# A change to a kernel

A Trainium2 kernel in Tile. Each change is traced through the code before it is run; then its result is given, and at the end why.

## The inputs

From the reference program:

~~~python
D_MODEL = 1024
BATCH = 1
SEQ = 1024
DEPTH = 1
CHUNK = 64
N_MIXERS = 2
SB_HEADS = 16
SB_HEAD_DIM = D_MODEL // SB_HEADS
Q_BLOCK = 128
LRU_WIDTH = D_MODEL
LRU_BLOCKS = 16
LRU_BLOCK_W = LRU_WIDTH // LRU_BLOCKS
LRU_C = 8.0
CONV_W = 4
D_FF = 2816
NORM_EPS = 1e-6
kernel_name = "macaron_stickbreak_rglru_hybrid"
_drawn_inputs = setup_inputs
def setup_inputs(seed: int = 0) -> dict:
    key = jax.random.key(seed)
    keys = iter(jax.random.split(key, 40))
    def normal(shape, scale):
        return jax.random.normal(next(keys), shape, jnp.float32) * scale
    def gain(n):
        return 1.0 + normal((n,), 0.02)
    def lam_init(n):
        a_c = jax.random.uniform(next(keys), (n,), jnp.float32, 0.9, 0.999)
        a = a_c ** (1.0 / LRU_C)
        return jnp.log(a) - jnp.log1p(-a)
    d, f, w = D_MODEL, D_FF, LRU_WIDTH
    p = {}
    p["x"] = normal((BATCH, SEQ, d), 1.0)
    p["l0_ff1_norm"] = gain(d)
    p["l0_ff1_w_in"] = normal((d, 2 * f), d ** -0.5)
    p["l0_ff1_w_out"] = normal((f, d), f ** -0.5)
    p["l0_mix_norm"] = gain(d)
    p["l0_sb_w_qkv"] = normal((d, 3 * SB_HEADS * SB_HEAD_DIM), d ** -0.5)
    p["l0_sb_q_norm"] = gain(SB_HEAD_DIM)
    p["l0_sb_k_norm"] = gain(SB_HEAD_DIM)
    p["l0_sb_w_o"] = normal((SB_HEADS * SB_HEAD_DIM, d), d ** -0.5)
    p["l0_ff2_norm"] = gain(d)
    p["l0_ff2_w_in"] = normal((d, 2 * f), d ** -0.5)
    p["l0_ff2_w_out"] = normal((f, d), f ** -0.5)
    p["l1_ff1_norm"] = gain(d)
    p["l1_ff1_w_in"] = normal((d, 2 * f), d ** -0.5)
    p["l1_ff1_w_out"] = normal((f, d), f ** -0.5)
    p["l1_mix_norm"] = gain(d)
    p["l1_lru_w_in"] = normal((d, 2 * w), d ** -0.5)
    p["l1_lru_conv_w"] = normal((CONV_W, w), CONV_W ** -0.5)
    p["l1_lru_conv_b"] = normal((w,), 0.01)
    p["l1_lru_w_r"] = normal((LRU_BLOCKS, LRU_BLOCK_W, LRU_BLOCK_W), LRU_BLOCK_W ** -0.5)
    p["l1_lru_b_r"] = normal((w,), 0.01)
    p["l1_lru_w_i"] = normal((LRU_BLOCKS, LRU_BLOCK_W, LRU_BLOCK_W), LRU_BLOCK_W ** -0.5)
    p["l1_lru_b_i"] = normal((w,), 0.01)
    p["l1_lru_lambda"] = lam_init(w)
    p["l1_lru_w_o"] = normal((w, d), w ** -0.5)
    p["l1_ff2_norm"] = gain(d)
    p["l1_ff2_w_in"] = normal((d, 2 * f), d ** -0.5)
    p["l1_ff2_w_out"] = normal((f, d), f ** -0.5)
    return p
def setup_inputs(seed=0):
    import zlib
    import numpy as np
    out = dict(_drawn_inputs(seed))
    spreads = {}
    factors = {'l0_ff1_norm': 5.878,
     'l0_mix_norm': 4.449,
     'l0_sb_q_norm': 8.0,
     'l0_sb_k_norm': 8.0,
     'l0_ff2_norm': 8.0}
    for name, (base, spread) in spreads.items():
        noise = np.random.default_rng([zlib.crc32(name.encode()), seed]).standard_normal(out[name].shape)
        drawn = base * np.exp(spread * noise) if base else spread * noise
        out[name] = __import__('jax').numpy.asarray(drawn.astype(out[name].dtype))
    for name, factor in factors.items():
        out[name] = (out[name] * factor).astype(out[name].dtype)
    return out
~~~

## The kernel

This version passes the check below. Parts that the changes do not touch are left out, as marked.

~~~python
from contextlib import ExitStack, contextmanager, nullcontext
from functools import partial
import concourse.bass as bass
import concourse.tile as tile
from concourse import mybir
from concourse._compat import with_exitstack
from concourse.masks import make_identity
F32 = mybir.dt.float32
F32R = mybir.dt.float32r
I32 = mybir.dt.int32
AF = mybir.ActivationFunctionType
ALU = mybir.AluOpType
AX = mybir.AxisListType
PSUM = bass.MemoryType.PSUM
P = 128
T = 1024
D = 1024
# ... lines 18 to 20 left out
NT = T // P
KD = D // P
NJ = F // P
NP = H // 2
EPS = 1e-6
NHALF = 512
ORDER = (4, 5, 6, 7, 0, 1, 2, 3)
BANKS = {"bz": 3, "bq": 2, "bt": 2, "bo": 1, "ka": 2, "kc": 2, "kb": 4, "ma": 4, "mb": 4}
ON_POOL = {"wo0", "wo1", "wo2"}
PARTS = {"a": 10.0, "b": 14.0, "c": 21.0, "d": 16.0}
PAIR = sum(PARTS.values())
# ... lines 32 to 36 left out
    (("b", 6.0), 4, (0, 7)), (("b", 11.0), 5, (0, 7)), (("c", 3.0), 0, (0, 7)), (("c", 9.0), 1, (0, 7)),
    (("c", 15.0), 6, (0, 8)), (("d", 1.5), 2, (0, 7)), (("d", 5.0), 3, (0, 7)), (("d", 8.5), 4, (7, 8)),
    (("d", 12.5), 5, (7, 8)), (("d", 17.0), 7, (0, 8)),
)
TURN, APPLY = 4.0, 2.3
RAW = 6
RH = 4
H_TILES = 8
# ... lines 45 to 51 stand in the diff
    (5, "ma", True, (((0, 0), -1), ((0, 1), 1))),
    (1, "mb", True, (((0, 0), 1), ((1, 1), 1))),
    (4, "ma", True, (((1, 0), 1),)),
    (3, "mb", True, (((0, 1), 1), ((1, 1), 1))),
    (7, "ma", False, (((0, 0), 1),)),
    (2, "mb", True, (((1, 0), 1), ((1, 1), -1))),
    (6, "ma", True, (((1, 1), 1),)),
)
EARLY_CHUNKS = 3
BY_BLOCK = 3
SOON = 40
ON_POOL_H = {2: (1,), 6: (1, 3, 5)}
LATE = ((4, (0, 1)), (4, (2, 3)))
W_OF = {
    1: ((0, 0), (1, 1), "add"), 2: ((0, 0),), 3: ((0, 1), (1, 1), "subtract"), 4: ((1, 0), (0, 0), "subtract"),
    5: ((1, 1),), 6: ((0, 0), (0, 1), "add"), 7: ((1, 0), (1, 1), "add"),
}
H_OF = {
    1: ((0, 0), (1, 1), "add"), 2: ((0, 1), (1, 1), "add"), 3: ((0, 0),), 4: ((1, 1),), 5: ((0, 0), (1, 0), "add"),
    6: ((0, 1), (0, 0), "subtract"), 7: ((1, 0), (1, 1), "subtract"),
}
PROJECTION = ("wa", "wb", "wc", "wd", "x0", "we", "wf", "wg", "wh", "wi", "wj", "wk", "wl", "x1")
WO_FIRST = ("raw2", "raw3", "raw4", "raw5", "wa", "wd", "wb", "wc")
WO_SECOND = ("we", "wf", "wg", "wh", "wi", "wj", "wk", "wl")
EARLY = ("bq",)
ROUND = ("bq", "bt", "bq", "bt", "bo")
@with_exitstack
def macaron_kernel(ctx, tc, x, g1, w1_in, w1_out, gm, w_qkv, gq, gk, w_o, g2, w2_in, w2_out, out):
    nc = tc.nc
    act, dve, pool_e, pe, sp = nc.scalar, nc.vector, nc.gpsimd, nc.tensor, nc.sync
# ... lines 82 to 87 stand in the diff
    @contextmanager
    def pools(*names, side=None):
        with ExitStack() as s:
            yield {n: s.enter_context(tc.tile_pool(name=n, bufs=2, side=side, reuse_waits="tile")) for n in names}
    psum = []
    @contextmanager
    def banks(name):
        with tc.tile_pool(name=name, bufs=1, space=PSUM, reuse_waits="tile") as p:
            psum.append((p, {}))
            yield
            psum.pop()
    @contextmanager
    def as_at(mark):
        now = tc.cur_priority
        tc.cur_priority = mark
        yield
        tc.cur_priority = now
    @contextmanager
    def sooner(n):
        n = min(n, tc.cur_priority)
        tc.cur_priority -= n
        yield
        tc.cur_priority += n
    def bank(tag):
        p, used = psum[-1]
        if tag not in IN_TURN:
            return p.tile([P, NHALF], F32, name=tag, bufs=BANKS[tag])
        i = used[tag] = (used.get(tag, -1) + 1) % BANKS[tag]
        return p.tile([P, NHALF], F32, name=f"{tag}{i}", bufs=1)
    def lay_banks():
        p, _ = psum[-1]
        for tag, i in (("ma", 0), ("ma", 1), ("mb", 0), ("mb", 1), ("ma", 2), ("ma", 3), ("mb", 2), ("mb", 3)):
            p.tile([P, NHALF], F32, name=f"{tag}{i}", bufs=1)
    def any_bank(tags=ROUND):
        turn[0] += 1
        return bank(tags[turn[0] % len(tags)])
    below = cpool.tile([P, 16], F32, name="below")
    ident = cpool.tile([P, P], F32, name="ident")
# ... lines 126 to 143 stand in the diff
        if y is None:
            y = pool.tile(shape, F32, name="rs_y")
            dve.tensor_scalar(a, ss, inv_n, EPS, op0=ALU.mult, op1=ALU.add)
        else:
            act.activation(a, ss, AF.Copy, scale=inv_n, bias=EPS)
        dve.tensor_scalar(y.bitcast(I32), a.bitcast(I32), -0.5, -550020641.0, op0=ALU.mult, op1=ALU.add)
        for _ in range(3):
            dve.scalar_tensor_tensor(out=u, in0=y, scalar=0.5, in1=a, op0=ALU.mult, op1=ALU.mult)
            dve.tensor_tensor(u, u, y, op=ALU.mult)
            dve.scalar_tensor_tensor(out=y, in0=u, scalar=1.5, in1=y, op0=ALU.subtract, op1=ALU.mult)
        return y
    def root(pool, ss, inv_n):
        n = ss.shape[-1]
        a, y = (pool.tile([P, n], F32, name=f"rs_{i}", bufs=b) for i, b in (("a", 4), ("y", 2)))
# ... lines 158 to 168 stand in the diff
        for i, tb in enumerate(tbs):
            for h in halves:
                junk = pl["hs"].tile([P, NHALF], F32, name="hs", bufs=1)
                act.activation(junk, row(tb, h), AF.Square, accum_out=ss[:, i, h : h + 1])
    def rates(pl, row, tbs, ss=None, pooled=False):
        n = len(tbs)
        if ss is None:
            ss = pl["xs"].tile([P, n, 2], F32, name="ss")
# ... lines 177 to 198 stand in the diff
                pe.transpose(tp[:, k * P : (k + 1) * P], xs[:, (4 * d + k) * P : (4 * d + k + 1) * P], ident)
            dst = (slice(None), slice(4 * d, 4 * d + 4), slice(tb * P, (tb + 1) * P))
            tp = tp.rearrange("p (k c) -> p k c", c=P)
            split(tp, xh[dst], xl[dst])
# ... lines 203 to 224 stand in the diff
        i = place[name] % n
        place[name] += 1
# ... lines 227 to 241 stand in the diff
    def operand_raw(pl, w_out, keep, m, c):
        qs = CHUNKS[c]
        n = len(qs)
        w_q = w_out.rearrange("(q j p) c -> p q j c", j=2, p=P)
        parts = []
        for j, h in W_OF[m][:2]:
            parts.append(raw_tile(pl).rearrange("p (q c) -> p q c", q=2)[:, :n])
            sp.dma_start(parts[-1], w_q[:, qs[0] : qs[0] + n, j, HALVES[h]])
        h = in_turn(pl, "rh", RH, [P, D], F32) if "rh0" in pl else raw_tile(pl)
        parts.append(h.rearrange("p (q c) -> p q c", q=2)[:, :n])
        sp.dma_start(parts[-1], keep[m][c])
        return parts
    def u_tile(pl):
        return in_turn(pl, "u", U_TILES, [P, 4, P], F32R)
    def small(pl, name):
# ... lines 257 to 299 stand in the diff
        def put(q, hb, behind=None):
            c = next(i for i, qs in enumerate(CHUNKS) if q in qs)
            for m in (3, 4, 1, 2, 6, 5, 7):
                of = H_OF[m]
                src = hb[of[0]]
                if len(of) == 3:
                    src = small(pl, "h")
                    if behind is not None:
                        dve.tensor_scalar(src[:, 0:1], behind, 1.0, None, op0=ALU.mult)
                    dve.tensor_tensor(src, hb[of[0]], hb[of[1]], op=getattr(ALU, of[2]))
                sp.dma_start(keep[m][c][:, q - CHUNKS[c][0], :], src)
        parts = []
        for i in (0, 1, 3):
            hi, lo = (pl[f"t{i}{n}"].tile([P, 4, NHALF], F32R, name=f"t{i}{n}", bufs=1) for n in "hl")
            for k in (slice(0, 2), slice(2, 4)):
                split(tl[i][:, k], hi[:, k], lo[:, k])
            parts.append([(hi[:, k], lo[:, k]) for k in range(4)])
# ... lines 317 to 321 left out
        t1, t2, t4 = parts
        t3 = quarter(0, T1)
        def prepare(raw, behind=None):
            a11, a12, a21, a22 = (columns(raw[d], j) for j in range(2) for d in range(2))
            f = {}
            us = {}
            def mix(n, x, y, op):
                f[n] = small(pl, "sf").rearrange("p (k c) -> p k c", c=P)
                if behind is not None:
                    dve.tensor_scalar(f[n][:, 0, 0:1], behind, 1.0, None, op0=ALU.mult)
                dve.tensor_tensor(f[n], x, y, op=op)
# ... lines 333 to 346 left out
        def seven(us, result):
# ... lines 348 to 363 left out
            product(c, us["s4"], b22, False)
            out(0, 1, c, s2)
            product(a, us["s3"], t3, False)
            s3 = copy(a)
            out(1, 1, a, s5)
            b = bank("kb")
            product(b, us["a22"], t4, True)
            out(1, 0, b, s3)
        more = ExitStack()
        pl = pl | more.enter_context(pools("sf", "s", "g", side="right"))
        before = hb
        for q in range(1, NQ):
            gs, hb = {}, {}
            def gate(j, t):
                gs[j, t] = small(pl, "g")
                return gs[j, t]
# ... lines 380 to 386 stand in the diff
                put(0, before, gs[0, 0][:, 0:1])
            for g in gs.values():
                act.activation(g, g, AF.Silu)
            us = prepare(stream(pl, w_in, q, 1), before[1, 1][:, 0:1] if q == 1 else None)
            if q == NQ - 1:
                last()
            seven(us, up)
            for k, h in hb.items():
                pool_e.tensor_tensor(h, h, gs[k], op=ALU.mult)
            put(q, hb)
        more.close()
    def ffn_out(pl, w_out, keep, x_from, ahead, at):
        place["rp"] = 0
        x_sb = [pl[f"x{h}"].tile([P, NT, NHALF], F32, name=f"x{h}", bufs=1) for h in range(2)]
        def room(n):
            i = PLACES[place["rp"] % len(PLACES)]
            place["rp"] += 1
            return pl[f"rp{i}"].tile([P, 2, NHALF], F32R, name="rp", bufs=1)[:, :n]
        def operands(m, c):
# ... lines 406 to 410 left out
            marks = *split(w[0], wh, wl, pool_e), *split(h, hh, hl, pool_e if c in ON_POOL_H.get(m, ()) else dve)
# ... lines 412 to 424 left out
        for m, tag, fresh, goes in SEVEN:
            last = m == SEVEN[-1][0]
            late = m == SEVEN[-2][0]
# ... lines 428 to 435 left out
            def add(ts, cs):
# ... lines 437 to 475 left out
    RAWS = [f"raw{i}" for i in range(RAW)]
    MIXED = [f"tl{i}" for i in (0, 1, 3, 2)]
    SPLIT = [f"t{i}{n}" for i in (0, 1, 3) for n in "hl"]
    def early(pl, w_out, keep, ahead):
        for c in range(EARLY_CHUNKS):
            m = SEVEN[0][0]
            ahead[m, c] = operand_raw(pl, w_out, keep, m, c)
    keep = keeps("k1")
    pending = []
    with pools(*RAWS) as pr:
        ops = {}
        right = ExitStack()
        tl = mixed(right.enter_context(pools(*MIXED, side="right")))
        with banks("ps1"), pools(*STREAM) as pa:
            with pools("x") as px, pools("xs", "hs", side="right") as pl:
                rows_of = {}
                def load_x(tbs):
# ... lines 493 to 519 stand in the diff
        norms = ExitStack()
        pn = norms.enter_context(pools("xs", "hs", side="right"))
        with banks("ps2"), pools(*SECOND) as pl:
            lay_banks()
            gain_m = load_gain(pn, gm)
            half = pn["xs"].tile([P, 4, 2], F32, name="half", bufs=1)
            def at(x_sb, m, where, ops):
                def row(tb, h):
                    return x_sb[h][:, tb, :]
                def store(row, tbs, hs):
                    for tb in tbs:
                        for h in hs:
                            sp.dma_start(x_keep[0][rows(tb), HALVES[h]], row(tb, h))
                def turn_rows(bk, n):
                    for _ in range(n):
                        pending.pop(0)(bk)
# ... lines 536 to 540 left out
                elif (m, where) == (2, 3):
                    late.append(rates(pn, row, (6, 7), pooled=True))
                elif (m, where) == (6, 0):
                    pending.extend(norm(pn, row, (6, 7), gain_m, r=late.pop(), behind=ops[4][2][3]))
                elif m == 2 and str(where).startswith("end"):
                    ts = slice(*((0, 2), (2, 4))[int(where[-1])])
                    squares(pn, row, range(4)[ts], half[:, ts], (0,))
                elif m == 6 and str(where).startswith("block"):
                    t = int(where[-1])
                    turn_rows("mb", (2, 0, 0, 1)[t])
                    squares(pn, row, (t,), half[:, t : t + 1], (1,))
                    last_norm = lambda: pending.extend(norm(pn, row, (t,), gain_m, half[:, t : t + 1], pooled=True))
                    if t < 3:
                        last_norm()
                    else:
                        late.append(last_norm)
                    stores.append(partial(store, row, (t,), (0, 1)))
            ffn_out(pl | pr, w1_out, keep, x, ops, at)
# ... lines 559 to 565 stand in the diff
        )))
        g_sb = []
        for nm, src in (("gq", gq), ("gk", gk)):
            t = cpool.tile([P, 1], F32, name=nm + "_sb")
            sp.dma_start(t, src)
            g_sb.append(t)
        def weights_of(p, state, behind, after=None):
            wh, wl = state["wq"] = {}, {}
            def step(n, k):
                if k % 4 == 0:
                    wq = pl[f"wq{(2 * p + k // 4) % 4}"]
                    state["h"], state["l"] = (wq.tile([P, 4, 3 * P], F32R, name=f"wq{n}", bufs=1) for n in "hl")
                h_, l_ = state["h"], state["l"]
                raw = pl["raw_qkv"].tile([P, 2, 3, P], F32, name="raw_qkv")
                src = w_qkv[k * P : (k + 2) * P, :].rearrange("(k p) (a c) -> p k a c", p=P, a=3)
                for i in range(2):
                    state["loaded"] = sp.dma_start(raw[:, i], src[:, i, :, p * P : (p + 1) * P]).ins
                ks = slice(k % 4, k % 4 + 2)
                raw = raw.rearrange("p k a c -> p k (a c)")
# ... lines 585 to 594 left out
        def qkv(p, state):
# ... lines 596 to 600 left out
            def step(half, i, ks):
# ... lines 602 to 605 left out
                room, ps = state["ps"][:, 3 * P :], state["ps"][:, : 3 * P]
# ... lines 607 to 642 left out
        def turned_qk(qk, a0):
            tp = bank("bz")
            for i in range(4):
                src = qk[:, i, a0 : a0 + 2, :].rearrange("p a b -> p (a b)")
                pe.transpose(tp[:, i * P : (i + 1) * P], src, ident)
            return tp
        def parts(tp, g, hi, lo):
            act.activation(hi, tp, AF.Copy, scale=g)
            dve.scalar_tensor_tensor(out=lo, in0=tp, scalar=g, in1=hi.bitcast(F32), op0=ALU.mult, op1=ALU.subtract)
        def prep_q(state, half):
            tp = turned_qk(state["qk", half], 0)
# ... lines 654 to 657 left out
        def prep_k(state, hd, half):
            kh_s, kl_s = state["k", hd, half] = [
                pl[f"st{half}"].tile([P, NHALF], F32R, name=f"k{n}_s{half}") for n in "hl"
            ]
            parts(turned_qk(state["qk", half], 4 - 2 * hd), g_sb[1], kh_s, kl_s)
        def scores(state, hd, half):
            w = state["w", hd, half] = {}
            def step(tb, kb):
# ... lines 666 to 674 left out
                c0 = s0 - tb * P
# ... lines 676 to 693 left out
        def values(state, p, hd, half):
# ... lines 695 to 699 left out
            def turn(sbs):
                w = state["w", hd, half]
                tp = bank("bt")
                n = 0
                for sb in sbs:
                    for i in range(max(blocks(sb), 2)):
                        c = (sb - tb0 - i) * P
                        src = w[tb0 + i][:, c : c + P] if i < blocks(sb) else first[:, P : 2 * P]
                        pe.transpose(tp[:, n : n + P], src, ident)
                        n += P
                th, tl = now[sbs] = [pl["th"].tile([P, NHALF], F32R, name=n) for n in ("th", "tl")]
                split(tp[:, :n], th[:, :n], tl[:, :n])
# ... lines 712 to 748 left out
        def spread(steps, t0, t1, at=0.5):
            plan.extend((t0 + (t1 - t0) * (i + at) / len(steps), f) for i, f in enumerate(steps))
        steps = qkv(0, states[0])
# ... lines 752 to 774 left out
        first = pl["first"].tile([P, NHALF], F32, name="first", bufs=1)
# ... lines 776 to 778 left out
        for p in range(-1, NP):
# ... lines 780 to 784 left out
            def put(part, t, f):
                plan.append((start[part] + t, f))
# ... lines 787 to 796 left out
            if nxt is not None:
# ... lines 798 to 803 left out
                put("c", 17.5 if p >= 0 else 20.0, partial(prep_k, nxt, 0, 1))
                put("d", 8.0, partial(prep_k, nxt, 1, 1))
            if this is not None:
                put("a", 5.0, partial(prep_q, this, 0))
                put("a", 7.5, partial(prep_k, this, 0, 0))
                put("b", 8.0, partial(prep_k, this, 1, 0))
            if 0 <= p < NP - 2:
                held = (
                    ((dve, 0, lambda s=nxt: s["r"][:, 0, 0:1]), (pool_e, 1, lambda s=nxt: s["qk", 1][:, 0, 4, 0:1])),
                    ((pool_e, 0, lambda s=nxt: s["qk", 0][:, 2, 0, 0:1]),),
                )
                for at, f in zip(LOADS, weights_of(p + 2, states[p + 2], held)):
                    put(*at, f)
            if p == NP - 2:
                def note(i, f):
                    pool_e.tensor_tensor(seen[:, i : i + 1], f(), f(), op=ALU.mult)
# ... lines 820 to 830 stand in the diff
    tl = mixed(right.enter_context(pools(*MIXED, side="right")))
    keep = keeps("k2")
    after = ExitStack()
    pr = after.enter_context(pools(*RAWS))
    pn = norms.enter_context(pools("xs", "hs", side="right"))
    with pools(*PROJECTION) as pl:
        pl = pl | pr | pn
        x_sb = [pl[f"x{h}"].tile([P, NT, NHALF], F32, name=f"x{h}", bufs=1) for h in range(2)]
        def out_weights(c, k, rooms):
            raw = pl[f"raw{k // 2 % 2}"].tile([P, D], F32, name="raw", bufs=1)
            sp.dma_start(
                raw.rearrange("p (k c) -> p k c", k=2),
                w_o[k * P : (k + 2) * P, c].rearrange("(k p) c -> p k c", p=P),
            )
            h_, l_ = (pl[n].tile([P, D], F32R, name=n.rstrip("2345"), bufs=1) for n in rooms[k : k + 2])
            if c is HALVES[0] and k < 6:
                there = seen[:, k // 2 : k // 2 + 1] if k < 4 else wo[-1][1][:, 0:1].bitcast(F32)
                pool_e.tensor_tensor((l_ if k < 4 else h_)[:, 0:1], there, there, op=ALU.mult)
            split(raw, h_, l_, lane(f"wo{k // 2}") if c is HALVES[0] else dve)
            return [(h_[:, s], l_[:, s]) for s in HALVES]
        def project(tb, ks, h, tags):
            o = any_bank(tags)
            t = rows(tb)
            mm3(o, [((xh[:, k, t], xl[:, k, t]), wo[k]) for k in ks])
            dve.tensor_tensor(x_sb[h][:, tb, :], o, x_sb[h][:, tb, :], op=ALU.add)
# ... lines 856 to 868 stand in the diff
        gain = load_gain(pl, g2)
        for tb in ORDER[4:]:
            project(tb, range(NP - 1, NP), 0, ROUND)
        wo = []
        for k in range(0, NP, 2):
            wo += out_weights(HALVES[1], k, WO_SECOND)
        ahead = [stream(pr, w2_in, 0, part) for part in range(2)]
        for i, tb in enumerate(ORDER):
            project(tb, range(NP), 1, ("bt",))
            for bk in ("bz", "bz" if i == 6 else "bq")[: len(pending)]:
                pending.pop(0)(bk, tl)
            for h, c in enumerate(HALVES):
                sp.dma_start(x_keep[1][rows(tb), c], x_sb[h][:, tb, :])
            if i % 2:
                pending.extend(norm(pl, lambda tb, h: x_sb[h][:, tb, :], ORDER[i - 1 : i + 1], gain))
    on_banks.close()
    def turn_rest():
        while pending:
            pending.pop(0)("kb", tl)
# ... lines 888 to 894 stand in the diff
        lay_banks()
        def at(x_sb, m, where, ops):
            tbs, hs = (), ()
            if (m, where) == (7, "end"):
                tbs, hs = (4, 5, 6, 7), (0, 1)
            elif (m, where) == (2, "end 0"):
                tbs, hs = (0, 1), (0,)
            elif (m, where) == (2, "end 1"):
                tbs, hs = (2, 3), (0,)
            elif m == 6 and str(where).startswith("block"):
                tbs, hs = (int(where[-1]),), (1,)
            for tb in tbs:
                for h in hs:
                    sp.dma_start(out[rows(tb), HALVES[h]], x_sb[h][:, tb, :])
        ffn_out(pl | pr, w2_out, keep, x_keep[1], ops, at)
    after.close()
def kernel(**inputs):
    import numpy as np
    import concourse.bacc as bacc
    from concourse.bass_utils import run_bass_kernel_spmd
    def row(g):
        return np.asarray(g).reshape(1, D)
    def twice(g):
# ... lines 918 to 924 stand in the diff
        "w_qkv": inputs["l0_sb_w_qkv"],
        "gq": twice(inputs["l0_sb_q_norm"]),
        "gk": twice(inputs["l0_sb_k_norm"]),
        "w_o": inputs["l0_sb_w_o"],
        "g2": row(inputs["l0_ff2_norm"]),
        "w2_in": inputs["l0_ff2_w_in"],
        "w2_out": inputs["l0_ff2_w_out"],
    }
    arrays = {k: np.ascontiguousarray(v) for k, v in arrays.items()}
    nc = bacc.Bacc("TRN2", target_bir_lowering=False, num_devices=1, dynamic_dma_scratch_size=2048)
    aps = {
        k: nc.dram_tensor(k, v.shape, mybir.dt.from_np(v.dtype), kind="ExternalInput").ap()
        for k, v in arrays.items()
    }
    aps["out"] = nc.dram_tensor("out", (T, D), F32, kind="ExternalOutput").ap()
# ... lines 940 to 943 left out
~~~

## The check

Each version is built for the chip and then run in the instruction-level simulator with its race detector on. The run must end, and the outputs must be finite and agree with the reference within bounds. A version can fail by a data race, a semaphore race, a deadlock, NaN or inf, wrong values, a read of memory that it has not written, or a refusal by the build. The simulator fills memory that was never written with NaN and refuses most reads of bytes that still belong to an earlier tile. Tile gives a tile its slot at its first write; tiles of one tag take their slots in the order in which the code first writes them, while other ready work may be reordered; a deadlock over slots is found when the kernel is built. The race detector takes semaphore waits and drains, with what follows from them, as order. Queue order serves between TensorE's matmuls and transposes, except in the row-tile case below; on another engine it does not order a compute instruction's write after an earlier compute instruction's read, whatever the distance. It also counts as data races, when nothing orders them, two engines on one PSUM bank and 32-partition quadrant, reads included; two matmuls from different row tiles of one tiling mode into one bank and quadrant; and two Pool instructions in which different Q7 cores both read or both write the same 16 partitions, the cores being counted from each operand's start partition. A wait on an engine's compute instruction covers its earlier compute instructions. Most reads of SBUF or PSUM bytes last written under another tensor's name are refused, padding included.

## Change 1, to the kernel above

~~~diff
--- before.py
+++ after.py
@@ -45,7 +45,11 @@
 U_TILES = 18
 PLACES = (9, 10, 11, 12, 8, 13, 14, 15, 4, 5, 6, 7, 3, 0, 2, 1)
 IN_TURN = ("ka", "kc", "kb", "ma", "mb")
-CHUNK = 256
+FIRST = (
+    ((0, 0, 256, (0, 1, 2)), (0, 256, 256, (0, 1, 2)), (0, 0, 512, (3,)), (1, 0, 512, (0, 1, 2, 3))),
+    ((0, 0, 512, (0, 1, 2, 3)), (1, 0, 512, (0, 1, 2, 3))),
+)
+IDLE = 13
 NQ = NJ // 2
 CHUNKS = ((0, 1), (2, 3), (4, 5), (6, 7), (8, 9), (10,))
 SEVEN = (
@@ -82,6 +86,7 @@
     cpool = ctx.enter_context(tc.tile_pool(name="cpool", bufs=1))
     dram = ctx.enter_context(tc.tile_pool(name="dram", bufs=1, space=bass.MemoryType.DRAM))
     turn = [0]
+    marks = {}
     place = {"u": 0, "rp": 0, "raw": 0, "rh": 0, "h": 0}
     def lane(name):
         return pool_e if name in ON_POOL else dve
@@ -126,18 +131,19 @@
     make_identity(nc, ident)
     xh = cpool.tile([P, KD, T], F32R, name="xh")
     xl = cpool.tile([P, KD, T], F32R, name="xl")
-    above = cpool.tile([P, 96], F32, name="above")
+    above = cpool.tile([P, 96 - KD], F32, name="above")
+    g1_sb = cpool.tile([P, KD], F32, name="g1_sb")
     power = cpool.tile([P, 1], F32, name="power")
     pool_e.memset(below, 0.0)
     pool_e.memset(above, 0.0)
     pool_e.memset(power, -0.5)
     x_keep = [dram.tile([T, D], F32, name=f"x_keep{i}") for i in range(2)]
     o_keep = [dram.tile([NP * P, T], F32, name=f"o_keep{n}") for n in "hl"]
+    def following(mark):
+        return tc.issue_after(mark) if mark is not None else nullcontext()
     def split(raw, hi, lo, engine=None):
-        return (
-            act.activation(hi, raw, AF.Copy).ins,
-            (engine or dve).tensor_tensor(lo, raw, hi.bitcast(F32), op=ALU.subtract).ins,
-        )
+        first = act.activation(hi, raw, AF.Copy).ins
+        return first, (engine or dve).tensor_tensor(lo, raw, hi.bitcast(F32), op=ALU.subtract).ins
     def rsqrt(pool, ss, inv_n, y=None):
         shape = list(ss.shape)
         a, u = (pool.tile(shape, F32, name=f"rs_{n}", bufs=2 if y is None else 1) for n in "au")
@@ -158,11 +164,11 @@
         pool_e.tensor_scalar(a, ss, inv_n, EPS, op0=ALU.mult, op1=ALU.add)
         pool_e.tensor_tensor(y, a, power.to_broadcast([P, n]), op=ALU.pow)
         return y
+    HALVES = [slice(c * NHALF, (c + 1) * NHALF) for c in range(2)]
     def load_gain(pl, g):
         t = pl["xs"].tile([P, D], F32, name="gain", bufs=1)
         sp.dma_start(t, g.broadcast_to([P, D]))
-        return t
-    HALVES = [slice(c * NHALF, (c + 1) * NHALF) for c in range(2)]
+        return [t[:, c] for c in HALVES]
     def rows(tb):
         return slice(tb * P, (tb + 1) * P)
     def squares(pl, row, tbs, ss, halves=(0, 1)):
@@ -177,22 +183,32 @@
             squares(pl, row, tbs, ss)
         st = pl["xs"].tile([P, n], F32, name="st")
         (pool_e if pooled else dve).tensor_tensor(st, ss[:, :, 0], ss[:, :, 1], op=ALU.add)
-        return root(pl["xs"], st, 1.0 / D) if pooled else rsqrt(pl["xs"], st, 1.0 / D)
+        return (root if pooled else rsqrt)(pl["xs"], st, 1.0 / D)
     def norm(pl, row, tbs, gain, ss=None, r=None, behind=None, pooled=False):
         if r is None:
             r = rates(pl, row, tbs, ss, pooled)
         turns = []
         for i, tb in enumerate(tbs):
             xs = pl["xs"].tile([P, D], F32, name="xs")
-            with tc.issue_after(behind) if behind is not None else nullcontext():
+            with following(behind):
                 for h in range(2):
                     dve.scalar_tensor_tensor(
-                        out=xs[:, HALVES[h]], in0=row(tb, h), scalar=r[:, i : i + 1], in1=gain[:, HALVES[h]],
+                        out=xs[:, HALVES[h]], in0=row(tb, h), scalar=r[:, i : i + 1], in1=gain[h],
                         op0=ALU.mult, op1=ALU.mult,
                     )
             turns.append(partial(turned, xs, tb))
         return turns
     def turned(xs, tb, bk, tl=None):
+        def mix(tp, d, t1, t2, t3, t4):
+            if tb >= 4:
+                act.activation(t4 if d else t1, tp, AF.Copy)
+            elif d == 0:
+                act.activation(t3, tp, AF.Copy)
+                dve.tensor_tensor(t1, tp, t1, op=ALU.subtract)
+            else:
+                dve.tensor_tensor(t3, tp, t3, op=ALU.subtract)
+                dve.tensor_tensor(t2, tp, t1, op=ALU.subtract)
+                pool_e.tensor_tensor(t4, t4, t2, op=ALU.subtract)
         for d in range(2):
             tp = bank(bk)
             for k in range(4):
@@ -203,22 +219,28 @@
             if tl is None:
                 continue
             q = (slice(None), slice(None), slice(tb % 4 * P, (tb % 4 + 1) * P))
-            t1, t2, t3, t4 = (t[q] for t in tl)
-            if tb >= 4:
-                act.activation(t4 if d else t1, tp, AF.Copy)
-            elif d == 0:
-                act.activation(t3, tp, AF.Copy)
-                dve.tensor_tensor(t1, tp, t1, op=ALU.subtract)
-            else:
-                dve.tensor_tensor(t3, tp, t3, op=ALU.subtract)
-                dve.tensor_tensor(t2, tp, t1, op=ALU.subtract)
-                pool_e.tensor_tensor(t4, t4, t2, op=ALU.subtract)
+            mix(tp, d, *(t[q] for t in tl))
+    def go(engine, emit):
+        with following(marks.get(engine)):
+            marks[engine] = emit().ins
     def mm3(dst, pairs, start=True, stop=True, onto=False):
         n = len(pairs)
         for i, ((ah, al), (bh, bl)) in enumerate(pairs):
             pe.matmul(dst, ah, bh, start=start and i == 0, stop=False, skip_group_check=onto)
             pe.matmul(dst, ah, bl, start=False, stop=False, skip_group_check=onto)
             pe.matmul(dst, al, bh, start=False, stop=stop and i == n - 1, skip_group_check=onto)
+    def mm3_late(dst, pairs, late):
+        n = len(pairs)
+        steps = []
+        for i in range(n + late):
+            if i < n:
+                steps.append((i, 0, 0))
+            if 0 < i <= n:
+                steps.append((i - 1, 0, 1))
+            if i >= late:
+                steps.append((i - late, 1, 0))
+        for i, (k, a, b) in enumerate(steps):
+            go("pe", lambda: pe.matmul(dst, pairs[k][0][a], pairs[k][1][b], start=i == 0, stop=i == len(steps) - 1))
     def mixed(pl):
         return [pl[f"tl{i}"].tile([P, 4, NHALF], F32, name=f"tl{i}", bufs=1) for i in range(4)]
     def in_turn(pl, name, n, shape, dt):
@@ -227,15 +249,14 @@
         return pl[f"{name}{i}"].tile(shape, dt, name=name, bufs=1)
     def raw_tile(pl):
         return in_turn(pl, "raw", RAW, [P, D], F32)
-    def stream(pl, w_in, q, part):
+    def stream(pl, w_in, q, part, pieces=1):
         c0 = part * F + q * 2 * P
-        halves = []
-        for d in range(2):
-            raw = raw_tile(pl).rearrange("p (k c) -> p k c", k=4)
-            sp.dma_start(
-                raw, w_in[d * NHALF : (d + 1) * NHALF, c0 : c0 + 2 * P].rearrange("(k p) c -> p k c", p=P)
-            )
-            halves.append(raw)
+        halves = [raw_tile(pl).rearrange("p (k c) -> p k c", k=4) for _ in range(2)]
+        for j in range(pieces):
+            for d, raw in enumerate(halves):
+                c = slice(j * 2 * P // pieces, (j + 1) * 2 * P // pieces)
+                src = w_in[d * NHALF : (d + 1) * NHALF, c0 + c.start : c0 + c.stop]
+                sp.dma_start(raw[:, :, c], src.rearrange("(k p) c -> p k c", p=P))
         return halves
     def columns(raw, j):
         return raw[:, :, j * P : (j + 1) * P]
@@ -257,43 +278,49 @@
         if name == "h":
             return in_turn(pl, "h", H_TILES, [P, NHALF], F32)
         return pl[name].tile([P, NHALF], F32, name=name, bufs={"s": 5, "sf": 4, "g": 5}[name])
-    def unit(pl, src, engine, behind=None):
+    def unit(pl, src, engine):
         hi, lo = u_tile(pl), u_tile(pl)
-        if behind is not None:
-            pool_e.tensor_tensor(lo[:, 0, 0:1], behind, behind, op=ALU.mult)
         split(src, hi, lo, engine)
         return hi, lo
     T0, T1 = HALVES[1], HALVES[0]
-    def first_weights(pl, raws, behind=None, at=0):
+    def first_weights(pl, raws, at=0):
         place["u"], place["h"] = at, at // 2 % H_TILES
         return {
-            (j, part): [unit(pl, columns(raws[part][d], j), pool_e, behind) for d in range(2)]
+            (j, part): [unit(pl, columns(raws[part][d], j), pool_e) for d in range(2)]
             for part in range(2)
             for j in range(2)
         }
-    def first_pair(pl, us, turns):
+    def first_pair(pl, us, turns, order, early=False):
         hb = {}
-        n = 0
-        for t, c in ((0, T0), (1, T1)):
-            ps = {key: bank("ka" if key[1] == 0 else "kc") for key in us}
-            for c0 in range(0, NHALF, CHUNK):
-                cc = slice(c.start + c0, c.start + c0 + CHUNK)
-                for i, (key, w) in enumerate(us.items()):
-                    if (n, i) in turns:
-                        turns[n, i]()
-                    mm3(
-                        ps[key][:, c0 : c0 + CHUNK],
-                        [
-                            ((w[k // 4][0][:, k % 4], w[k // 4][1][:, k % 4]), (xh[:, k, cc], xl[:, k, cc]))
-                            for k in range(KD)
-                        ],
-                    )
-                n += 1
+        ps = {}
+        left = [sum(len(ks) for t_, _, _, ks in order if t_ == t) for t in range(2)]
+        for n, (t, c0, width, ks) in enumerate(order):
+            if t not in ps:
+                ps[t] = {key: bank("ka" if key[1] == 0 else "kc") for key in us}
+            c = (T0, T1)[t].start + c0
+            cc = slice(c, c + width)
+            for i, key in enumerate(us):
+                if i not in ks:
+                    continue
+                if (n, i) in turns:
+                    turns[n, i]()
+                w = us[key]
+                pairs = [
+                    ((w[k // 4][0][:, k % 4], w[k // 4][1][:, k % 4]), (xh[:, k, cc], xl[:, k, cc])) for k in range(KD)
+                ]
+                to = ps[t][key][:, c0 : c0 + width]
+                if early:
+                    mm3_late(to, pairs, 4)
+                else:
+                    mm3(to, pairs)
+            left[t] -= len(ks)
+            if left[t]:
+                continue
             for j in range(2):
                 h = small(pl, "h")
                 g = pl[f"h{(place['h'] + 3) % H_TILES}"].tile([P, NHALF], F32, name="h", bufs=1)
-                act.activation(g, ps[j, 0], AF.Silu)
-                dve.tensor_tensor(h, ps[j, 1], g, op=ALU.mult)
+                act.activation(g, ps[t][j, 0], AF.Silu)
+                dve.tensor_tensor(h, ps[t][j, 1], g, op=ALU.mult)
                 hb[j, t] = h
         return hb
     def ffn_in(pl, w_in, keep, tl, hb, right, last):
@@ -380,7 +407,9 @@
             def up(j, t):
                 hb[j, t] = small(pl, "h")
                 return hb[j, t]
-            with sooner(SOON if q == 1 else 0):
+            with sooner(SOON if q == 1 else 0), ExitStack() as held:
+                for mark in marks.pop("open", ()):
+                    held.enter_context(tc.issue_after(mark))
                 us = prepare(stream(pl, w_in, q, 0))
             seven(us, gate)
             if q == 1:
@@ -493,27 +522,161 @@
                     for tb in tbs:
                         rows_of[tb] = px["x"].tile([P, D], F32, name="x", bufs=NT)
                         sp.dma_start(rows_of[tb], x[rows(tb), :])
-                def normed(tbs):
-                    pending.extend(norm(pl, lambda tb, h: rows_of[tb][:, HALVES[h]], tbs, gain))
-                def turn_rows(tbs):
-                    while pending:
-                        pending.pop(0)("kb", tl)
-                    if tbs:
-                        normed(tbs)
+                act.dma_start(g1_sb, g1)
+                ss, mean, r = (
+                    pl["xs"].tile([P, NT * n], F32, name=nm, bufs=1) for nm, n in (("ss", 2), ("mean", 1), ("r", 1))
+                )
+                xs = {}
+                zeros = xl[:, KD - 1, :NHALF]
+                pool_e.memset(zeros.bitcast(F32), 0.0)
+                go("pool", lambda: pool_e.tensor_tensor(r[:, :1], ident[:, :1], power, op=ALU.pow))
+                idle = bank("kc")
+                for _ in range(IDLE):
+                    go("pe", lambda: pe.matmul(idle, zeros[:, :P], zeros, start=True, stop=True))
+                def square(tb, h, engine="act"):
+                    if tb not in xs:
+                        xs[tb] = pl["xs"].tile([P, D], F32, name="xs")
+                    x_, to = rows_of[tb][:, HALVES[h]], ss[:, 2 * tb + h : 2 * tb + h + 1]
+                    if engine == "act":
+                        junk = pl["hs"].tile([P, NHALF], F32, name="hs", bufs=1)
+                        go("act", lambda: act.activation(junk, x_, AF.Square, scale=D ** -0.5, accum_out=to))
+                    else:
+                        go("dve", lambda: dve.scalar_tensor_tensor(
+                            out=xs[tb][:, HALVES[h]], in0=x_, scalar=1.0 / D, in1=x_, op0=ALU.mult, op1=ALU.mult,
+                            accum_out=to,
+                        ))
+                def rate(tb, n=1):
+                    parts = ss[:, 2 * tb : 2 * (tb + n)].rearrange("p (t h) -> p t h", h=2)
+                    to = slice(tb, tb + n)
+                    go("pool", lambda: pool_e.scalar_tensor_tensor(
+                        out=mean[:, to], in0=parts[:, :, 0], scalar=EPS, in1=parts[:, :, 1], op0=ALU.add, op1=ALU.add,
+                    ))
+                    go("pool", lambda: pool_e.tensor_tensor(r[:, to], mean[:, to], power.to_broadcast([P, n]), op=ALU.pow))
+                def scale(tb, h):
+                    go("dve", lambda: dve.tensor_scalar(
+                        xs[tb][:, HALVES[h]], rows_of[tb][:, HALVES[h]], r[:, tb : tb + 1], None, op0=ALU.mult
+                    ))
+                us, src_of = {}, {}
+                def high(j, part, d, engine="act"):
+                    hi, lo = u_tile(pa), u_tile(pa)
+                    us.setdefault((j, part), []).append((hi, lo))
+                    src = src_of[j, part, d] = columns(ahead[part][d], j)
+                    if engine == "act":
+                        go("act", lambda: act.activation(hi, src, AF.Copy))
+                    else:
+                        go("dve", lambda: dve.tensor_copy(hi, src))
+                def low(j, part, d, engine="pool", behind=None):
+                    (hi, lo), src = us[j, part][d], src_of[j, part, d]
+                    if behind is not None:
+                        go("pool", lambda: pool_e.tensor_tensor(lo[:, 0, 0:1], behind, behind, op=ALU.mult))
+                    e = pool_e if engine == "pool" else dve
+                    go(engine, lambda: e.tensor_tensor(lo, src, hi.bitcast(F32), op=ALU.subtract))
+                def turn(tbs, ks):
+                    w = len(tbs) * P
+                    banks_of = [bank("kb") for _ in range(len(ks) * w // NHALF)]
+                    tps = {}
+                    for i, k in enumerate(ks):
+                        tps[k] = banks_of[i * w // NHALF][:, i * w % NHALF : i * w % NHALF + w]
+                        for n, tb in enumerate(tbs):
+                            go("pe", lambda: pe.transpose(
+                                tps[k][:, n * P : (n + 1) * P], xs[tb][:, k * P : (k + 1) * P], ident
+                            ))
+                    return tps
+                def high_x(tps, tbs):
+                    c = slice(tbs[0] * P, (tbs[-1] + 1) * P)
+                    for k, tp in tps.items():
+                        go("act", lambda: act.activation(xh[:, k, c], tp, AF.Copy, scale=g1_sb[:, k : k + 1]))
+                def less(out, tp, k, of):
+                    go("dve", lambda: dve.scalar_tensor_tensor(
+                        out=out, in0=tp, scalar=g1_sb[:, k : k + 1], in1=of, op0=ALU.mult, op1=ALU.subtract
+                    ))
+                def low_x(tps, tbs):
+                    c = slice(tbs[0] * P, (tbs[-1] + 1) * P)
+                    for k, tp in tps.items():
+                        less(xl[:, k, c], tp, k, xh[:, k, c].bitcast(F32))
+                def whole_x(tbs):
+                    c, q = slice(tbs[0] * P, (tbs[-1] + 1) * P), slice(tbs[0] % 4 * P, (tbs[-1] % 4 + 1) * P)
+                    for d, t in ((0, tl[0]), (1, tl[3])):
+                        go("pool", lambda: pool_e.tensor_tensor(
+                            t[:, :, q], xh[:, 4 * d : 4 * d + 4, c].bitcast(F32),
+                            xl[:, 4 * d : 4 * d + 4, c].bitcast(F32), op=ALU.add,
+                        ))
                 load_x(ORDER[:2])
-                gain = load_gain(pl, g1)
-                ahead = [stream(pr, w1_in, 0, 0)]
+                ahead = [stream(pr, w1_in, 0, 0, 2)]
                 load_x(ORDER[2:4])
                 ahead.append(stream(pr, w1_in, 0, 1))
                 load_x(ORDER[4:])
-                for tb in ORDER[:2]:
-                    normed((tb,))
-                us = first_weights(pa | pr, ahead, pending[1].args[0][:, D - 1 :])
-                turn_rows(ORDER[2:4])
-                at = {(0, 3): 4, (1, 1): 6, (2, 1): 8}
-                hb = first_pair(
-                    pa | pr, us, {w: lambda i=i: turn_rows(ORDER[i : i + 2]) for w, i in at.items()}
-                )
+                place["u"], place["h"] = 0, 0
+                for tb in (4, 5):
+                    square(tb, 0)
+                    square(tb, 1, "dve")
+                    rate(tb)
+                for tb in (4, 5):
+                    for h in range(2):
+                        scale(tb, h)
+                behind = xs[5][:, D - 1 :]
+                for d in range(2):
+                    high(0, 0, d)
+                high(1, 0, 0, "dve")
+                tps = turn((4, 5), range(KD))
+                for d in range(2):
+                    low(0, 0, d, behind=None if d else behind)
+                high_x(tps, (4, 5))
+                low_x(tps, (4, 5))
+                high(1, 0, 1)
+                for d in range(2):
+                    low(1, 0, d)
+                for tb in (6, 7):
+                    square(tb, 0)
+                    square(tb, 1, "dve")
+                    rate(tb)
+                for d in range(2):
+                    high(0, 1, d)
+                for d in range(2):
+                    low(0, 1, d, "dve")
+                    for h in range(2):
+                        scale(6 + d, h)
+                behind = xs[7][:, D - 1 :]
+                for d in range(2):
+                    high(1, 1, d)
+                for d in range(2):
+                    low(1, 1, d, behind=None if d else behind)
+                square(0, 0)
+                square(0, 1)
+                square(1, 0)
+                square(1, 1, "dve")
+                rate(0, 2)
+                whole_x((4, 5))
+                def second_half():
+                    tps = turn((6, 7), range(KD))
+                    high_x(tps, (6, 7))
+                    low_x(tps, (6, 7))
+                    for tb in (2, 3):
+                        square(tb, 0)
+                        square(tb, 1, "dve")
+                    rate(2, 2)
+                    whole_x((6, 7))
+                    for tb in range(4):
+                        for h in range(2):
+                            scale(tb, h)
+                    marks["open"] = [marks[e] for e in ("act", "dve", "pool")]
+                def first_rows(d):
+                    tps = turn(range(4), range(4 * d, 4 * d + 4))
+                    high_x(tps, range(4))
+                    if d == 0:
+                        for k, tp in tps.items():
+                            go("act", lambda: act.activation(tl[2][:, k], tp, AF.Copy, scale=g1_sb[:, k : k + 1]))
+                    low_x(tps, range(4))
+                    for k, tp in tps.items():
+                        t1, t2, t3, t4 = (t[:, k % 4] for t in tl)
+                        if d == 0:
+                            less(t1, tp, k, t1)
+                        else:
+                            less(t3, tp, k, t3)
+                            less(t2, tp, k, t1)
+                            go("pool", lambda: pool_e.tensor_tensor(t4, t4, t2, op=ALU.subtract))
+                turns = {(1, 0): second_half, (2, 3): partial(first_rows, 0), (3, 0): partial(first_rows, 1)}
+                hb = first_pair(pa | pr, us, turns, FIRST[0], True)
             with pools(*SPLIT) as pt:
                 ffn_in(pa | pr | pt, w1_in, keep, tl, hb, right, lambda: early(pr, w1_out, keep, ops))
         late, stores = [], []
@@ -559,7 +722,7 @@
     on_banks = ExitStack()
     on_banks.enter_context(banks("psa"))
     seen = cpool.tile([P, 2], F32, name="seen")
-    marks = []
+    spots = []
     with ExitStack() as stack:
         pl = dict(stack.enter_context(pools(
             "raw_qkv", "wq1", "wq0", "wq2", "wq3", "vst0", "qk1", "qk0", "vst1", "sq", "st1", "st0",
@@ -820,11 +983,11 @@
                 put("c", 14.0, partial(note, 0, lambda s=nxt: s["qk", 1][:, 0, 4, 0:1]))
                 put("d", 1.0, partial(note, 1, lambda s=nxt: s["k", 0, 1][1][:, 0:1].bitcast(F32)))
                 put("c", 10.0, partial(load_o, 1))
-                put("d", 15.5, lambda: marks.append(tc.cur_priority))
+                put("d", 15.5, lambda: spots.append(tc.cur_priority))
             if p == NP - 1:
                 put("a", 2.5, partial(load_o, 0))
                 for at, _, _ in SHARES:
-                    put(*at, lambda: marks.append(tc.cur_priority))
+                    put(*at, lambda: spots.append(tc.cur_priority))
         for _, f in sorted(plan, key=lambda e: e[0]):
             f()
     right = ExitStack()
@@ -856,13 +1019,13 @@
         wo = []
         place["raw"] = 2
         for k in range(0, NP, 2):
-            with as_at(marks[0]):
+            with as_at(spots[0]):
                 wo += out_weights(HALVES[0], k, WO_FIRST)
-        with as_at(marks[0]):
+        with as_at(spots[0]):
             for tb in ORDER:
                 sp.dma_start(x_sb[0][:, tb, :], x_keep[0][rows(tb), HALVES[0]])
         for i, (_, tb, pairs) in enumerate(SHARES):
-            with as_at(marks[1 + i]):
+            with as_at(spots[1 + i]):
                 project(tb, range(*pairs), 0, EARLY if i + 1 < len(SHARES) else ("bt",))
         for tb in ORDER:
             sp.dma_start(x_sb[1][:, tb, :], x_keep[0][rows(tb), HALVES[1]])
@@ -888,7 +1051,7 @@
         norms.close()
     ops = {}
     with banks("ps3"), pools(*STREAM) as pa:
-        hb = first_pair(pa | pr, first_weights(pa | pr, ahead, at=8), {(0, 3): turn_rest})
+        hb = first_pair(pa | pr, first_weights(pa | pr, ahead, at=8), {(0, 3): turn_rest}, FIRST[1])
         with pools(*SPLIT) as pt:
             ffn_in(pa | pr | pt, w2_in, keep, tl, hb, right, lambda: early(pr, w2_out, keep, ops))
     with banks("ps4"), pools(*SECOND) as pl:
@@ -918,7 +1081,7 @@
         return np.ascontiguousarray(np.concatenate([g, g]).reshape(P, 1))
     arrays = {
         "x": np.ascontiguousarray(np.asarray(inputs["x"])[0, ::-1]),
-        "g1": row(inputs["l0_ff1_norm"]),
+        "g1": np.ascontiguousarray(np.asarray(inputs["l0_ff1_norm"]).reshape(KD, P).T),
         "w1_in": inputs["l0_ff1_w_in"],
         "w1_out": inputs["l0_ff1_w_out"],
         "gm": row(inputs["l0_mix_norm"]),
~~~

### Trace

**Step 1. The diff in order.**
- Constants: `CHUNK` goes; `FIRST` (pass orders) and `IDLE = 13` come.
- `marks = {}` holds the last instruction per engine; the old list becomes `spots`.
- `above` shrinks by `KD` columns and `g1_sb` [128, 8] is added; `following` is new and `split` is reworded.
- `load_gain` returns two halves; `norm` uses `gain[h]`; `HALVES` moves up.
- `turned` gets an inner `mix`; `go` and `mm3_late` are new; `stream` can load in pieces.
- `unit` and `first_weights` lose `behind`; `first_pair` walks an order table.
- The `q == 1` prepare block is held behind `marks["open"]`.
- The start of the first feed-forward part is rewritten: squares, rates, scales, highs, lows, transposes in `turn`, tags `xs`, `hs`, `ss`, `mean`, `r`, banks `kb`, `ka`, `kc`.
- The second `first_pair` takes `FIRST[1]`; the host passes `g1` as [128, 8].

**Step 2. Gain layout.** The host gives `reshape(KD, P).T`, so element [p, k] is gain k*128+p. After `pe.transpose(... xs[tb][:, k * P : (k + 1) * P], ident)`, partition p of block k is feature k*128+p, and `scale=g1_sb[:, k : k + 1]` uses the same index. `act.dma_start(g1_sb, g1)` writes all 8 columns before any read. The layout agrees.

**Step 3. Order of `first_pair`.** With `FIRST[0]`: n=0 covers columns 512:768 (blocks 4, 5) for keys 0, 1, 2; n=1 covers 768:1024 (blocks 6, 7); n=2 covers 512:1024 for key 3; n=3 covers 0:512 for all keys. `left` is [3+3+1, 4] = [7, 4]; it reaches 0 for t=0 after n=2. Key order by `setdefault` is (0,0), (1,0), (0,1), (1,1). `second_half` is emitted at (1, 0), before the first use of blocks 6 and 7. `first_rows(0)` is emitted at (2, 3) and `first_rows(1)` at (3, 0), before columns 0:512 are read. Every operand is produced before its use in program order.

**Step 4. `mm3_late`.** n=8, late=4: trip 0 gives (0,0,0); trip 4 gives (4,0,0), (3,0,1), (0,1,0); trip 11 gives (7,1,0). There are 24 steps, 8 of each product; start falls on step 0 only and stop on the last. Could the start at n=1 hurt the finished 256 columns of the same bank? The Trainium skill's PSUM page says `first_mm` clears bits and not data, and no later matmul adds to those columns. The sums stand.

**Step 5. Banks.** `idle` takes `kc0`; then `ps[0]` takes `ka0`, `ka1`, `kc1`, `kc0`. The second `kc0` tile waits for the idle matmuls, all on the same engine and emitted earlier. `kb` is taken 4 times by each of four `turn` calls; each set is read by `high_x` and `low_x` before the next. Nothing sticks here. The idle operand `xl[:, KD - 1, :NHALF]` is filled by `pool_e.memset(zeros.bitcast(F32), 0.0)` first, and is later rewritten by `low_x`, which Tile orders after the reads.

**Step 6. Slots of `xs`.** `pools` opens each pool with `bufs=2`. The new line is `xs[tb] = pl["xs"].tile([P, D], F32, name="xs")`, with no `bufs` of its own, whereas `rows_of` gives `bufs=NT` and `ss`, `mean`, `r` give `bufs=1`. So all eight `xs` tiles share two slots. Is that enough?

First writes in code order: `square(4, 1, "dve")` writes xs[4] (slot A); `square(5, 1, "dve")` writes xs[5] (slot B). `turn((4, 5), range(KD))` reads both and is their last reader. `square(6, 1, "dve")` then gets A and `square(7, 1, "dve")` gets B.

`square(0, 0)` and `square(0, 1)` use the "act" path, which writes `hs` and not xs[0], so xs[0] has a handle and no slot. `square(1, 1, "dve")` writes xs[1] and needs A or B, which are freed by `turn((6, 7), range(KD))` in `second_half`. That is emitted later, so is there already a cycle?

**Step 7. The wait of xs[1].** The transposes of blocks 6 and 7 need `scale(6 + d, h)` on DVE, emitted before `square(1, 1, "dve")`. In the PE chain they follow the n=0 matmuls, which need `xl` of blocks 4, 5 and the lows of keys 0, 1, 2: `low(0, 0)`, `low(1, 0)`, `low(0, 1)`, all emitted earlier too. Nothing on that path follows xs[1]'s write, so DVE merely stalls and then xs[1] gets a slot. No cycle at this point.

**Step 8. Blocks 0 to 3.** In `second_half`, `square(2, 1, "dve")` writes xs[2] and takes the other slot once blocks 6 and 7 are turned. Now both slots hold xs[1] and xs[2]. The next first write is `square(3, 1, "dve")` into xs[3]. It needs xs[1] or xs[2] to be released.

Who reads those last? `first_rows(d)` calls `turn(range(4), range(4 * d, 4 * d + 4))`, whose loops transpose, for each k, `xs[tb]` for tb = 0, 1, 2, 3. The final readers of xs[1] and xs[2] are the transposes of k=7 in `first_rows(1)`. In the `go("pe", ...)` chain these come after the k=0 transposes of xs[3] and xs[0].

The transposes of xs[3] need `scale(3, h)`, which writes the very tile that has no slot; `scale(3, h)` also follows `square(3, 1, "dve")` in the DVE chain. So xs[3]'s first write waits for the release of xs[1] or xs[2]; that release waits for PE transposes chained behind a transpose of xs[3]; and that waits for xs[3]'s write.

Even without the chains, could another order escape? `scale(1, h)` needs `rate(0, 2)`, which is available. With the `issue_after` edges PE is not free to reorder: `turn` issues tb 0 first at k=0, and xs[0] is first written in `scale(0, 0)`, which follows xs[3]'s first write in the DVE chain. Four tiles must live together in two slots, so the cycle is closed on every schedule.

**Step 9. Remaining places.** `junk` in `hs` is one slot used only by ACT, in order. `place["u"]` hands out 16 of 18 u tiles, so no reuse falls inside the block. `rate` runs on Pool over SBUF operands only; `whole_x` likewise, so Pool never reads PSUM. `first_pair` for the second part uses `FIRST[1]` with `turn_rest` at (0, 3), and key 3 is in that pass, so the hook fires. `gain` halves are consistent across `load_gain(pn, gm)` and `load_gain(pl, g2)`. Whether the builder accepts an F32R matmul operand last written by an F32 memset cannot be settled from the Trainium skill; that remains a smaller possibility of a refusal while tracing.

**Step 10. Weighing.** The `xs` slot cycle is certain on any schedule and would be met when the build assigns slots, before a simulation could start. The refusal of step 9 is only possible. The forecast is a deadlock found by the build over tag `xs`, at the first write of xs[3].

Verdict before the run: it deadlocks (chance of passing: 5 in 100).

### Result

The version was refused by the build.

~~~text
ValueError: I-294: Engine Pool is invalid for TensorScalarPtr instruction. Must be DVE. A scalar_tensor_tensor runs only on the Vector engine (DVE), and the compiler refuses the program. Use nc.vector.scalar_tensor_tensor
  line 613, in macaron_kernel: rate(tb)
  line 551, in rate: go("pool", lambda: pool_e.scalar_tensor_tensor(
  line 225, in go: marks[engine] = emit().ins
  line 551, in <lambda>: go("pool", lambda: pool_e.scalar_tensor_tensor(
~~~

## Trying a fix

I-294 refuses `pool_e.scalar_tensor_tensor`, reached from `rate(tb)` at line 613 through lines 551 and 225: only DVE runs it. The change folded both partial sums and `EPS` into one Pool instruction. `tensor_tensor` and `tensor_scalar`, already used on Pool, supply `mean` there. Two slips stand behind it. Steps 6 to 8 hold: four `xs` tiles, two slots. Four 4 KiB slots would likely overflow SBUF, but all eight `x` tiles stay live, so scaling goes in place and `xs` holds only discarded squares. `def turn(tbs, ks)` rebinds the list `turn = [0]`, so `turn[0] += 1` in `any_bank` would later subscript a function; the function is renamed. The warm-up `pow` raises 127 zeros of `ident[:, :1]` to -0.5, giving inf; a zero exponent avoids it.

~~~diff
--- before.py
+++ after.py
@@ -527,14 +527,11 @@
                     pl["xs"].tile([P, NT * n], F32, name=nm, bufs=1) for nm, n in (("ss", 2), ("mean", 1), ("r", 1))
                 )
-                xs = {}
                 zeros = xl[:, KD - 1, :NHALF]
                 pool_e.memset(zeros.bitcast(F32), 0.0)
-                go("pool", lambda: pool_e.tensor_tensor(r[:, :1], ident[:, :1], power, op=ALU.pow))
+                go("pool", lambda: pool_e.tensor_tensor(r[:, :1], ident[:, :1], above[:, :1], op=ALU.pow))
                 idle = bank("kc")
                 for _ in range(IDLE):
                     go("pe", lambda: pe.matmul(idle, zeros[:, :P], zeros, start=True, stop=True))
                 def square(tb, h, engine="act"):
-                    if tb not in xs:
-                        xs[tb] = pl["xs"].tile([P, D], F32, name="xs")
                     x_, to = rows_of[tb][:, HALVES[h]], ss[:, 2 * tb + h : 2 * tb + h + 1]
                     if engine == "act":
@@ -542,6 +539,7 @@
                         go("act", lambda: act.activation(junk, x_, AF.Square, scale=D ** -0.5, accum_out=to))
                     else:
+                        junk = pl["xs"].tile([P, NHALF], F32, name="xs")
                         go("dve", lambda: dve.scalar_tensor_tensor(
-                            out=xs[tb][:, HALVES[h]], in0=x_, scalar=1.0 / D, in1=x_, op0=ALU.mult, op1=ALU.mult,
+                            out=junk, in0=x_, scalar=1.0 / D, in1=x_, op0=ALU.mult, op1=ALU.mult,
                             accum_out=to,
                         ))
@@ -549,11 +547,12 @@
                     parts = ss[:, 2 * tb : 2 * (tb + n)].rearrange("p (t h) -> p t h", h=2)
                     to = slice(tb, tb + n)
-                    go("pool", lambda: pool_e.scalar_tensor_tensor(
-                        out=mean[:, to], in0=parts[:, :, 0], scalar=EPS, in1=parts[:, :, 1], op0=ALU.add, op1=ALU.add,
+                    go("pool", lambda: pool_e.tensor_tensor(mean[:, to], parts[:, :, 0], parts[:, :, 1], op=ALU.add))
+                    go("pool", lambda: pool_e.tensor_scalar(
+                        mean[:, to], mean[:, to], 1.0, EPS, op0=ALU.mult, op1=ALU.add
                     ))
                     go("pool", lambda: pool_e.tensor_tensor(r[:, to], mean[:, to], power.to_broadcast([P, n]), op=ALU.pow))
                 def scale(tb, h):
                     go("dve", lambda: dve.tensor_scalar(
-                        xs[tb][:, HALVES[h]], rows_of[tb][:, HALVES[h]], r[:, tb : tb + 1], None, op0=ALU.mult
+                        rows_of[tb][:, HALVES[h]], rows_of[tb][:, HALVES[h]], r[:, tb : tb + 1], None, op0=ALU.mult
                     ))
                 us, src_of = {}, {}
@@ -572,5 +571,5 @@
                     e = pool_e if engine == "pool" else dve
                     go(engine, lambda: e.tensor_tensor(lo, src, hi.bitcast(F32), op=ALU.subtract))
-                def turn(tbs, ks):
+                def turn_x(tbs, ks):
                     w = len(tbs) * P
                     banks_of = [bank("kb") for _ in range(len(ks) * w // NHALF)]
@@ -580,5 +579,5 @@
                         for n, tb in enumerate(tbs):
                             go("pe", lambda: pe.transpose(
-                                tps[k][:, n * P : (n + 1) * P], xs[tb][:, k * P : (k + 1) * P], ident
+                                tps[k][:, n * P : (n + 1) * P], rows_of[tb][:, k * P : (k + 1) * P], ident
                             ))
                     return tps
@@ -615,9 +614,9 @@
                     for h in range(2):
                         scale(tb, h)
-                behind = xs[5][:, D - 1 :]
+                behind = rows_of[5][:, D - 1 :]
                 for d in range(2):
                     high(0, 0, d)
                 high(1, 0, 0, "dve")
-                tps = turn((4, 5), range(KD))
+                tps = turn_x((4, 5), range(KD))
                 for d in range(2):
                     low(0, 0, d, behind=None if d else behind)
@@ -637,5 +636,5 @@
                     for h in range(2):
                         scale(6 + d, h)
-                behind = xs[7][:, D - 1 :]
+                behind = rows_of[7][:, D - 1 :]
                 for d in range(2):
                     high(1, 1, d)
@@ -649,5 +648,5 @@
                 whole_x((4, 5))
                 def second_half():
-                    tps = turn((6, 7), range(KD))
+                    tps = turn_x((6, 7), range(KD))
                     high_x(tps, (6, 7))
                     low_x(tps, (6, 7))
@@ -662,5 +661,5 @@
                     marks["open"] = [marks[e] for e in ("act", "dve", "pool")]
                 def first_rows(d):
-                    tps = turn(range(4), range(4 * d, 4 * d + 4))
+                    tps = turn_x(range(4), range(4 * d, 4 * d + 4))
                     high_x(tps, range(4))
                     if d == 0:
~~~

Both Pool forms in `rate` already occur in the kernel. The squares are read before `rate` yields the factor that scales `x` in place, and Tile orders the overwrite; eight `x` slots serve all eight blocks, so the cycle over two slots goes. Tag `xs` shrinks to 4 KiB in all, and `any_bank` finds its list again. The remaining risk is a fault in the rewritten start that shows only when scheduled or run, such as an order edge or the zero fill for F32R. Chance of passing: 70 in 100.

The patched version passed the check.

The pass confirms the Pool pair in `rate`; no hunk was tested alone, so the slot cycle, the name clash and the inf are not proven, and no chip ran it. The patch cures the fault but gives up the fused sum and `xs` as a separate scaled copy. `dve.scalar_tensor_tensor` was another place. "Would likely overflow SBUF" guesses at left-out lines. "Steps 6 to 8 hold" is too broad: Pool also reads xs[5], as `behind`.

## Why change 1 failed

The message gives the rule: a scalar_tensor_tensor runs only on the Vector engine. It is enforced inside `emit()` while the kernel is still being traced, before the schedule or the slots of any tile are decided.

The passing kernel before the change had this instruction too, but its printed calls are all on `dve`; its Pool work in `root` used `pool_e.tensor_scalar` and `pool_e.tensor_tensor`.

On a chip. The build refuses this version, so no program exists and nothing reaches a chip.

The trace in hindsight. Step 9 left the gap. It closed `rate` with "Pool over SBUF operands only", which checks the memory but not whether Pool has the instruction. The contrast with `root` marked `rate` as a new pairing of engine and instruction.

Step 9's doubt about the F32 memset into `zeros` was not borne out: the patched version keeps the memset and the idle matmuls, and it passed.

Step 10 ranked the slot cycle first, though the illegal instruction here is refused at emission. The cycle of steps 6 to 8 was not run. It looks likely, since four `xs` tiles must live together in two slots; the patched version scales the `x` tiles in place, so it lacks that fault. Step 6 misnames the last reader of xs[5]: `behind = xs[5][:, D - 1 :]` is read on Pool by the `low(0, 0, d, ...)` call with `d` 0, which is emitted after `turn((4, 5), range(KD))`; the cycle does not rest on this.

No step saw that `def turn(tbs, ks):` rebinds the kernel's `turn = [0]`, which `any_bank` later indexes as `turn[0] += 1`. That would likely have stopped tracing in `project`; the patched version renames the function.

To carry over. When a change moves arithmetic to another engine, check that the engine runs each instruction as well as that it reaches the operands' memory; a scalar_tensor_tensor on any engine but DVE is refused, here as it was emitted, before any slot or ordering question arose.
